# A change to a kernel

A Trainium2 kernel in Tile. Each change is traced through the code before it is run; then its result is given, and at the end why.

## The inputs

From the reference program:

~~~python
D_MODEL = 1024
BATCH = 1
SEQ = 512
DEPTH = 1
CHUNK = 64
D_CONV = 1024
CONV_WIDTH = 3
HEAD_DIM = 64
N_HEADS = 16
D_ATT = N_HEADS * HEAD_DIM
Q_BLOCK = 128
N_GROUPS = 4
EXPERTS_PER_GROUP = 8
N_EXPERTS = N_GROUPS * EXPERTS_PER_GROUP
TOP_K = 2
D_EXPERT = 512
MOE_BLOCK = 256
EPS = 1e-6
SPLITS = (D_CONV, D_CONV, D_CONV, D_ATT, D_ATT, D_ATT, N_HEADS, D_MODEL, D_MODEL)
D_IN_PROJ = sum(SPLITS)
kernel_name = "hybrid_conv_fox_hiermoe_block"
_drawn_inputs = setup_inputs
def setup_inputs(seed: int = 0) -> dict:
    key = jax.random.key(seed)
    ks = jax.random.split(key, 20)
    f32 = jnp.float32
    nrm = lambda k, shape, fan: jax.random.normal(k, shape, f32) * (fan ** -0.5)
    return {
        "x": jax.random.normal(ks[0], (BATCH, SEQ, D_MODEL), f32),
        "norm_mix_g": 1.0 + 0.02 * jax.random.normal(ks[1], (D_MODEL,), f32),
        "w_in": nrm(ks[2], (D_MODEL, D_IN_PROJ), D_MODEL),
        "conv_w": nrm(ks[3], (CONV_WIDTH, D_CONV), CONV_WIDTH),
        "conv_b": 0.01 * jax.random.normal(ks[4], (D_CONV,), f32),
        "b_forget": jax.random.uniform(ks[5], (N_HEADS,), f32, 1.0, 6.0),
        "w_conv_out": nrm(ks[6], (D_CONV, D_MODEL), D_CONV),
        "w_att_out": nrm(ks[7], (D_ATT, D_MODEL), D_ATT),
        "w_out": nrm(ks[8], (D_MODEL, D_MODEL), D_MODEL),
        "norm_ffn_g": 1.0 + 0.02 * jax.random.normal(ks[9], (D_MODEL,), f32),
        "w_router_group": nrm(ks[10], (D_MODEL, N_GROUPS), D_MODEL),
        "w_router_expert": nrm(ks[11], (N_GROUPS, D_MODEL, EXPERTS_PER_GROUP), D_MODEL),
        "w_e_gate": nrm(ks[12], (N_EXPERTS, D_MODEL, D_EXPERT), D_MODEL),
        "w_e_up": nrm(ks[13], (N_EXPERTS, D_MODEL, D_EXPERT), D_MODEL),
        "w_e_down": nrm(ks[14], (N_EXPERTS, D_EXPERT, D_MODEL), D_EXPERT),
        "norm_final_g": 1.0 + 0.02 * jax.random.normal(ks[15], (D_MODEL,), f32),
    }
def setup_inputs(seed=0):
    import zlib
    import numpy as np
    out = dict(_drawn_inputs(seed))
    spreads = {}
    factors = {'conv_b': 4.929, 'norm_final_g': 2.864}
    for name, (base, spread) in spreads.items():
        noise = np.random.default_rng([zlib.crc32(name.encode()), seed]).standard_normal(out[name].shape)
        drawn = base * np.exp(spread * noise) if base else spread * noise
        out[name] = __import__('jax').numpy.asarray(drawn.astype(out[name].dtype))
    for name, factor in factors.items():
        out[name] = (out[name] * factor).astype(out[name].dtype)
    return out
~~~

## The kernel

This version passes the check below. Parts that the changes do not touch are left out, as marked.

~~~python
import math
from contextlib import ExitStack
from itertools import islice
import numpy as np
import concourse.bass as bass
import concourse.bacc as _bacc
import concourse.tile as _tile
from concourse import bass_utils, mybir
from concourse.masks import make_identity
from concourse._compat import with_exitstack
F32 = mybir.dt.float32
F32R = mybir.dt.float32r
BF = mybir.dt.bfloat16
I32 = mybir.dt.int32
U32 = mybir.dt.uint32
AF = mybir.ActivationFunctionType
ALU = mybir.AluOpType
AX = mybir.AxisListType
PSUM = bass.MemoryType.PSUM
DRAM = bass.MemoryType.DRAM
P = 128
T = 512
D = 1024
NK = D // P
NTB = T // P
NH = 16
DH = 64
EPS = 1e-6
CW = 256
NEG = -1e30
BIG = 1 << 16
NB_B = 6
NHALF, XHALF = 5, 1
GRP = 3
GROUPS = [2] + [3] * 10
ORDER = [p + 16 * j for p in range(16) for j in range(2)]
COL_B, COL_C, COL_U = 0, 1024, 2048
COL_Q, COL_K, COL_V = 3072, 4096, 5120
COL_F, COL_GC, COL_GA = 6144, 6160, 7184
@with_exitstack
def block_kernel(ctx, tc, x, norm_mix_g, w_in, conv_w, conv_b, b_forget, w_conv_out,
# ... lines 42 to 46 left out
    const = ctx.enter_context(tc.tile_pool(name="const", bufs=1))
    dram = ctx.enter_context(tc.tile_pool(name="dram", bufs=1, space=DRAM))
    identf = const.tile([P, P], F32, name="identf")
    make_identity(nc, identf)
    identb = const.tile([P, P], BF, name="identb")
    nc.vector.tensor_copy(identb, identf)
    maskb = const.tile([P, P], BF, name="maskb")
# ... lines 54 to 56 left out
    eps_t = const.tile([P, 1], F32, name="eps_t")
    nc.vector.memset(eps_t, EPS)
    wrm = const.tile([P, P], BF, name="wrm")
    nc.vector.memset(wrm, 0.0)
    def warm(ps, n, rhs=None):
        if rhs is None:
            ps, rhs = ps.rearrange("p (a b) -> p a b", b=P), wrm.unsqueeze(1).to_broadcast([P, T // P, P])
        for _ in range(n):
            nc.tensor.matmul(ps, wrm, rhs, start=True, stop=True)
    wraw = ctx.enter_context(tc.tile_pool(name="wraw", bufs=2))
    whl = ctx.enter_context(tc.tile_pool(name="whl", bufs=NHALF))
    ph1 = ExitStack()
    hpool = ph1.enter_context(tc.tile_pool(name="hpool", bufs=1))
    psp = ph1.enter_context(tc.tile_pool(name="psp", bufs=2, space=PSUM))
    def split(src, hi, lo, eng=nc.vector):
        nc.scalar.activation(hi, src, AF.Copy)
        eng.tensor_sub(lo, src, hi.bitcast(F32))
    HK = NK // 2
    def half(name, pool=whl):
        return (pool.tile([P, HK * CW], F32R, tag="whi", name=f"whi_{name}"),
                pool.tile([P, HK * CW], F32R, tag="wlo", name=f"wlo_{name}"))
    def load_w(src, name):
        return split_w(load_raw(src, name), name)
    def load_raw(src, name):
        raw = wraw.tile([P, NK, CW], F32, tag="wraw", name=f"raw_{name}")
        nc.sync.dma_start(raw, src.rearrange("(k p) f -> p k f", p=P))
        return raw
    def split_w(raw, name):
        res = ([], [])
        for i in range(2):
            hl = [t.rearrange("p (k f) -> p k f", k=HK) for t in half(f"{name}_{i}")]
            split(raw[:, i * HK:(i + 1) * HK], hl[0], hl[1])
            for r, t in zip(res, hl):
                r.append(t)
        return res
    def blk(t, k, sl):
        return t[k // HK][:, k % HK, sl] if isinstance(t, list) else t[:, k, sl]
    def mm3(ps, lhs, rhs, lsl, rsl, mid=None):
        i = 0
        for k in range(NK):
            if k == HK and mid:
                mid()
            for a, b in ((0, 0), (0, 1), (1, 0)):
                nc.tensor.matmul(ps, blk(lhs[a], k, lsl), blk(rhs[b], k, rsl),
                                 start=i == 0, stop=i == 3 * NK - 1)
                i += 1
    hT = (hpool.tile([P, NK, T], F32R, name="hT_hi"), hpool.tile([P, NK, T], F32R, name="hT_lo"))
    def rsqrt_steps(pairs, pool):
        cs = []
        for i, (dst, ss) in enumerate(pairs):
            v, vh, y, t = (pool.tile([P, ss.shape[1]], F32, tag=f"rs_{c}{i}", name=f"rs_{c}{i}") for c in "vhyt")
# ... lines 108 to 129 left out
    def rsqrt(pairs, pool):
        for _ in rsqrt_steps(pairs, pool):
            pass
    attx = ExitStack()
    att = attx.enter_context(tc.tile_pool(name="att", bufs=2, side="right"))
    ps_s = attx.enter_context(tc.tile_pool(name="ps_s", bufs=2, space=PSUM))
    ps_t = attx.enter_context(tc.tile_pool(name="ps_t", bufs=2, space=PSUM))
    ps_o = attx.enter_context(tc.tile_pool(name="ps_o", bufs=2, space=PSUM))
    def pt_tile(a, i):
        return att.tile([P, 1408], F32R, tag=f"PT{a}{i}", name=f"PT{a}{i}", bufs=1)
    def p_tile(name):
        return att.tile([P, 1280], F32, tag="P", name=name)
    vv = {}
    def v_tiles(g):
        for j in range(2):
            vv[2 * g + j] = att.tile([P, NTB, 2, 2, DH], F32R, tag="v", name=f"v{2 * g + j}", bufs=3)
    def v_out(g, t0, ps):
        n = ps.shape[1]
        for j in range(2):
            hi, lo = (vv[2 * g + j][:, t0:t0 + n, :, a] for a in range(2))
            pj = ps[:, :, j * P:(j + 1) * P].rearrange("p t (r d) -> p t r d", r=2)
            nc.scalar.activation(hi, pj, AF.Copy)
            nc.vector.tensor_sub(lo, pj, hi.bitcast(F32))
    qk = {}
    def qk_mm(nm, pair, w, early=False):
        ps = (ps_o if early else psp).tile([P, T], F32, tag="o" if early else "proj", name=f"ps{nm}{pair}")
        j = pair % 2
        mm3(ps, w, hT, slice(j * P, (j + 1) * P), slice(0, T))
        return ps
    def qk_out(nm, pair, ps):
        if nm == "q":
            sc = 1.0 / math.sqrt(DH)
            qs = att.tile([P, 2, T], F32R, tag="q", name=f"q{pair}", bufs=3)
        else:
            kh = att.tile([P, 2, T], F32R, tag="khi", name=f"khi{pair}", bufs=3)
            kl = att.tile([P, T], F32R, tag="klo", name=f"klo{pair}", bufs=3)
# ... lines 166 to 176 left out
    def proj_qk(g):
        for nm, c0 in (("q", COL_Q), ("k", COL_K)):
            w = load_w(w_in[:, c0 + g * CW:c0 + (g + 1) * CW], f"{nm}{g}")
            for pair in (2 * g, 2 * g + 1):
                qk_out(nm, pair, qk_mm(nm, pair, w))
                yield
    NV = 4 * NK
    cols = const.tile([P, NV], F32, name="cols")
    ncd = dram.tile([NH, T], F32, name="ncd")
    with tc.tile_pool(name="s0", bufs=2) as s0:
        xs = [s0.tile([P, D], F32, name=f"xt{tb}", bufs=1) for tb in range(NTB)]
        gmix = s0.tile([P, D], F32, name="gmix", bufs=1)
        vrow = s0.tile([NV, P], F32, name="vrow", bufs=1)
        bfb = s0.tile([P, NH], F32, name="bfb", bufs=1)
        fz = s0.tile([P, NTB, NH], F32, name="fz", bufs=1)
        VW = CW + NH
        with tc.manual_schedule():
            nc.sync.dma_start(xs[0], x[0:P])
            nc.scalar.dma_start(gmix, norm_mix_g.rearrange("(o d) -> o d", o=1).to_broadcast([P, D]))
            sq0 = s0.tile([P, 1], F32, name="sq0", bufs=1)
# ... lines 197 to 216 left out
            ss = [s0.tile([P, 1], F32, name=f"ss{tb}", bufs=1) for tb in range(NTB)]
            rstd = [s0.tile([P, 1], F32, name=f"rstd{tb}", bufs=1) for tb in range(NTB)]
            psv = {}
            def square(tb):
                sq = s0.tile([P, D], F32, tag="sq", name="sq", bufs=1)
                nc.scalar.activation(sq, xs[tb], AF.Square, accum_out=ss[tb])
            def factors(*tbs):
                return rsqrt_steps([(rstd[tb], ss[tb]) for tb in tbs], s0)
            pts = {}
            def scale_x(tb, h):
                hs = slice(h * T, (h + 1) * T)
                nc.vector.scalar_tensor_tensor(xs[tb][:, hs], xs[tb][:, hs], rstd[tb], gmix[:, hs],
                                               op0=ALU.mult, op1=ALU.mult)
            def transp_x(tb):
                for k4 in range(2):
                    pt = ps_t.tile([P, 4, P], F32, tag="t", name="pt")
                    for k in range(4):
                        kk = 4 * k4 + k
                        nc.tensor.transpose(pt[:, k], xs[tb][:, kk * P:(kk + 1) * P], identf)
                    pts[k4] = pt
            def split_x(tb, k4):
                ks, ts_ = slice(4 * k4, 4 * k4 + 4), slice(tb * P, (tb + 1) * P)
                nc.scalar.activation(hT[0][:, ks, ts_], pts[k4], AF.Copy)
                nc.vector.tensor_sub(hT[1][:, ks, ts_], pts[k4], hT[0][:, ks, ts_].bitcast(F32))
            def lo_v(i):
                for eng, ks in ((nc.vector, slice(0, 2)), (nc.gpsimd, slice(2, 4))):
                    eng.tensor_sub(vw[1][i][:, ks], raws[i][:, ks], vw[0][i][:, ks].bitcast(F32))
            def v_mm(tb, i):
                if i == 0:
                    psv[tb] = (psp if tb % 2 else ps_o).tile([P, 1, VW], F32, tag="proj" if tb % 2 else "o",
                                                             name=f"psv{tb}")
                for a, b in ((0, 0), (1, 0), (0, 1)):
                    for k in range(i * HK, (i + 1) * HK):
                        nc.tensor.matmul(psv[tb][:, 0], blk(hT[a], k, slice(tb * P, (tb + 1) * P)),
                                         blk(vw[b], k, slice(0, VW)),
                                         start=k == 0 and a == b, stop=k == NK - 1 and b == 1)
            def v_end(tb):
                v_out(0, tb, psv[tb])
                nc.vector.tensor_add(fz[:, tb], psv[tb][:, 0, CW:VW], bfb)
            warm(ps_o.tile([P, T], F32, tag="o", name="pwarm0"), 20)
# ... lines 257 to 310 left out
            pv = ps_s.tile([P, T], F32, tag="s", name="pv")
# ... lines 312 to 315 left out
            az, e, e2, s, s2, acc = (s0.tile([P, NTB, NH], F32, name=f"f_{c}", bufs=1)
# ... lines 317 to 332 left out
            pf = ps_t.tile([NH, T], F32, tag="t", name="pf")
            for tb in range(NTB):
                nc.tensor.transpose(pf[:, tb * P:(tb + 1) * P], acc[:, tb], identf)
            zero = s0.tile([NH, T], F32, name="zero", bufs=1)
            nc.gpsimd.memset(zero, 0.0)
            ncum = s0.tile([NH, T], F32, name="ncum", bufs=1)
# ... lines 339 to 343 left out
    opool = ph1.enter_context(tc.tile_pool(name="opool", bufs=1))
    NSG = 3
    sgp = opool.tile([P, NSG, T], F32, name="sgp")
    def gate_units():
        for fb in range(NSG):
            if fb % 2 == 0:
                w = load_w(w_in[:, COL_GA + fb * P:COL_GA + fb * P + CW], f"ga{fb}")
            ps = psp.tile([P, T], F32, tag="proj", name=f"pga{fb}")
            mm3(ps, w, hT, slice((fb % 2) * P, (fb % 2 + 1) * P), slice(0, T))
            nc.scalar.activation(sgp[:, fb], ps, AF.Sigmoid)
            yield
    oT = (opool.tile([P, NK, T], F32R, tag="ohi", name="oT_hi"),
          opool.tile([P, NK, T], F32R, tag="olo", name="oT_lo"))
    PT_OFF = (0, 512, 896, 1152)
    PT_Q0 = (0, 128, 256, 256)
    P_OFF = (0, 128, 384, 768)
    with attx:
# ... lines 361 to 366 left out
        def proj_v(g):
            w = load_w(w_in[:, COL_V + g * CW:COL_V + (g + 1) * CW], f"v{g}")
            v_tiles(g)
            for t2 in range(2):
                ps = psp.tile([P, 2, CW], F32, tag="proj", name=f"psv{g}_{t2}")
                for j in range(2):
                    tb = 2 * t2 + j
                    mm3(ps[:, j], hT, w, slice(tb * P, (tb + 1) * P), slice(0, CW))
                v_out(g, 2 * t2, ps)
                yield
        def gen_units():
            for g in range(1, 4):
                gen = proj_qk(g)
                yield from islice(gen, 3)
                yield from proj_v(g)
                yield from gen
            yield from gate_units()
        st = {}
        def scores(h):
# ... lines 386 to 388 left out
            nct = att.tile([P, T], F32, tag="nct", name=f"nct{h}")
            nc.scalar.dma_start(nct, ncd[h:h + 1].to_broadcast([P, T]))
            Pt = p_tile(f"P{h}")
            mx = att.tile([P, NTB], F32, tag="mx", name=f"mx{h}")
            sm = att.tile([P, NTB], F32, tag="sm", name=f"sm{h}")
            for qb in range(NTB):
                kw = (qb + 1) * P
                n = max(kw, 256)
                ps = ps_s.tile([P, T], F32, tag="s", name=f"s{h}_{qb}")
# ... lines 398 to 415 left out
        def transp(h):
            Pt = st.pop(h)
            PT = PTs[h % 2]
            for kb in range(NTB):
                ps = ps_t.tile([P, T], F32, tag="t", name=f"t{h}_{kb}")
                n = (NTB - kb) * P
                for qb in range(kb, NTB):
                    nc.tensor.transpose(ps[:, (qb - kb) * P:(qb - kb + 1) * P],
                                        Pt[:, P_OFF[qb] + kb * P:P_OFF[qb] + (kb + 1) * P], identf)
                o = PT_OFF[kb] + (P if kb == 3 else 0)
                nc.scalar.activation(PT[0][:, o:o + n], ps[:, :n], AF.Copy)
                nc.vector.tensor_sub(PT[1][:, o:o + n], ps[:, :n], PT[0][:, o:o + n].bitcast(F32))
        def pvmm(h):
            pair, r = h // 2, (h % 2) * DH
            v = vv[pair]
            PT = PTs[h % 2]
            po = ps_o.tile([P, T], F32, tag="o", name=f"o{h}")
# ... lines 433 to 440 left out
            of = att.tile([P, T], F32, tag="of", name=f"of{h}", bufs=1)
# ... lines 442 to 447 left out
        def run_units(upto):
            nonlocal done
            while done < upto:
                next(units)
                done += 1
        NU = 18 + NSG
# ... lines 454 to 464 left out
    x2p = ctx.enter_context(tc.tile_pool(name="x2p", bufs=1, side="right"))
    rt = ctx.enter_context(tc.tile_pool(name="rt", bufs=1, side="right"))
    h2d = dram.tile([T, D], F32, name="h2d")
    iot512 = rt.tile([P, T], F32, name="iot512")
    iotf = iot512[:, 0:P]
    me8s = rt.tile([P, NTB, 8], F32, name="me8s")
    exs = rt.tile([P, NTB, 5], F32, name="exs")
    cnt = rt.tile([P, 32], F32, name="cnt")
    cmi = rt.tile([P, 1], I32, name="cmi")
    M12s = rt.tile([P, NTB, 2, 32], BF, name="M12s")
    A12 = rt.tile([P, NTB, 2, DH], BF, name="A12")
    rks = rt.tile([P, NTB, 2], F32, name="rks")
    rs2 = rt.tile([P, NTB], F32, name="rs2")
    gfd = rt.tile([P, 32], F32, name="gfd")
    gidx = rt.tile([P, 16], I32, name="gidx")
    xos = ExitStack()
    ps_a = xos.enter_context(tc.tile_pool(name="ps_a", bufs=2, space=PSUM, side="right"))
    mgs = ExitStack()
    mga = mgs.enter_context(tc.tile_pool(name="mga", bufs=1, side="right"))
    if True:
        mT = (mga.tile([P, NK, T], F32R, name="mT_hi"), mga.tile([P, NK, T], F32R, name="mT_lo"))
        with tc.tile_pool(name="mg", bufs=2, side="right") as mg, \
                tc.tile_pool(name="ps_m", bufs=4, space=PSUM) as ps_m:
            ioti = mg.tile([P, T], I32, tag="sg", name="ioti")
            nc.gpsimd.iota(ioti, pattern=[[1, T]], base=0, channel_multiplier=0)
            nc.vector.tensor_copy(iot512, ioti)
            m = x2p.tile([P, NK, T], F32, name="m")
            x2 = m.rearrange("p (b k) t -> p b (k t)", b=NTB)
            def gated(w_src, src, col, last):
                for c in range(D // CW):
# ... lines 495 to 502 left out
                    for j in range(2):
                        fb = 2 * c + j
                        sl = slice(j * P, (j + 1) * P)
                        if last or fb >= NSG:
                            pg = ps_m.tile([P, T], F32, tag="m", name=f"pg{col}_{fb}")
                            mm3(pg, wg, hT, sl, slice(0, T))
                            sg = mg.tile([P, T], F32, tag="sg", name=f"sg{col}_{fb}")
# ... lines 510 to 512 left out
                        py = ps_m.tile([P, T], F32, tag="m", name=f"py{col}_{fb}")
# ... lines 514 to 523 left out
            tT = (opool.tile([P, NK, T], F32R, tag="ohi", name="tT_hi"),
                  opool.tile([P, NK, T], F32R, tag="olo", name="tT_lo"))
            for c in range(D // CW):
                pcs = {}
                for nm, col in (("c", COL_C), ("u", COL_U), ("b", COL_B)):
                    w = load_w(w_in[:, col + c * CW:col + (c + 1) * CW], f"{nm}{c}")
                    for j in range(2):
                        fb = 2 * c + j
                        ps = ps_m.tile([P, T], F32, tag="m", name=f"p{nm}{fb}")
                        mm3(ps, w, hT, slice(j * P, (j + 1) * P), slice(0, T))
                        if nm == "c":
                            cs = mg.tile([P, T], F32, tag="cs", name=f"cs{fb}")
                            nc.scalar.activation(cs, ps, AF.Copy)
                            pcs[j] = cs
                        elif nm == "u":
                            zz = mg.tile([P, T + 2], F32, tag="zz", name=f"zz{fb}")
                            nc.vector.memset(zz[:, 0:2], 0.0)
                            nc.vector.tensor_mul(zz[:, 2:], ps, pcs[j])
                            acc = mg.tile([P, T], F32, tag="acc", name=f"acc{fb}")
# ... lines 543 to 545 left out
                            for i in (1, 2):
                                nc.vector.scalar_tensor_tensor(acc, zz[:, i:i + T], cw[i], acc,
                                                               op0=ALU.mult, op1=ALU.add)
                            pcs[j] = acc
                        else:
# ... lines 551 to 555 left out
        wrawb = ctx.enter_context(tc.tile_pool(name="wrawb", bufs=NB_B))
        whx = ctx.enter_context(tc.tile_pool(name="whx", bufs=XHALF))
        xtp = ctx.enter_context(tc.tile_pool(name="xtp", bufs=1))
# ... lines 559 to 561 left out
        def chunk_ap(part, n, i):
            e = ORDER[n]
            src = w_e_down[e, i * CW:(i + 1) * CW] if part == "d" else \
                (w_e_gate if part == "g" else w_e_up)[e, i * T:(i + 1) * T]
            return src.rearrange("(k p) f -> p k f", p=P)
        def chunk(part, n, i, raw=None, eng=nc.sync):
            if raw is None:
                c = nchunk[0]
                nchunk[0] += 1
                pool = early[c] if c < len(early) else late[(c - len(early)) % len(late)]
                name = f"raw_{part}{ORDER[n]}_{i}"
                raw = (moa.tile([P, NK * CW], F32, tag="X", name=name, bufs=1) if pool is None else
                       pool.tile([P, NK * CW], F32, tag="wraw", name=name))
            src = chunk_ap(part, n, i)
            v = raw.rearrange("p (k f) -> p k f", k=src.shape[1])
            eng.dma_start(v, src)
            return v
        def use_order():
            yield ("g", 0, 0)
            for n in range(33):
                if n < 32:
                    yield ("g", n, 1)
                for part in "ud" if n == 31 else "du":
                    for i in range(2):
                        if part == "d" and n > 0:
                            yield (part, n - 1, i)
                        if part == "u" and n < 32:
                            yield (part, n, i)
                if n + 1 < 32:
                    yield ("g", n + 1, 0)
        uses, loaded = list(use_order()), {}
        held = [("u", 0, 1), ("d", 0, 0), ("d", 0, 1)]
        loads = [u for u in uses if u not in held]
        def prefetch(n, eng=nc.sync):
            for _ in range(n):
                u = loads.pop(0)
                loaded[u] = chunk(*u, eng=eng)
        def load_held(us, eng=nc.sync, parts=range(2)):
            for u in us:
                if u[0] == "u":
                    loaded[u] = chunk(*u, raw=moa.tile([P, NK * CW], F32, tag="XT", name="raw_u"))
                    continue
                if u not in loaded:
                    loaded[u] = [moa.tile([P, D], F32, tag="Y", name=f"yraw{i}") if u[2] == 0 else
                                 xtp.tile([P, D], F32, tag=f"xt{i + 2}", name=f"xraw{i}") for i in range(2)]
                for i in parts:
                    eng.dma_start(loaded[u][i], chunk_ap(*u)[:, i])
        def take():
            u = uses.pop(0)
            while u not in loaded:
                prefetch(1)
            return loaded.pop(u)
        def rows(raws):
            return [raw[i] if isinstance(raw, list) else raw[:, i] for raw in raws for i in range(2)]
        nhalf = [0]
        def split_hi(raw, i, name):
            pool = whl if nhalf[0] % (NHALF + XHALF) != 1 else whx
            nhalf[0] += 1
            hl = [t.rearrange("p (k f) -> p k f", k=2) for t in half(f"{name}_{i}", pool)]
            nc.scalar.activation(hl[0], raw[:, 2 * i:2 * i + 2], AF.Copy)
            return hl
        def split_lo(raw, i, hl, eng=nc.vector):
            eng.tensor_sub(hl[1], raw[:, 2 * i:2 * i + 2], hl[0].bitcast(F32))
            return hl
        def split_half(raw, i, name, early=False):
            return split_lo(raw, i, split_hi(raw, i, name), nc.gpsimd if early else nc.vector)
        rx = xos.enter_context(tc.tile_pool(name="rx", bufs=1))
        xo_ = xos.enter_context(tc.tile_pool(name="xo", bufs=2))
        ps_b = xos.enter_context(tc.tile_pool(name="ps_b", bufs=2, space=PSUM))
        ps_c = xos.enter_context(tc.tile_pool(name="ps_c", bufs=2, space=PSUM))
        if True:
            gffn = rx.tile([P, D], F32, name="gffn")
            nc.sync.dma_start(gffn, norm_ffn_g.rearrange("(o d) -> o d", o=1).to_broadcast([P, D]))
            wr = rx.tile([P, NK, 40], F32, name="wr")
            nc.vector.memset(wr[:, :, 36:40], 0.0)
            gcol = rx.tile([P, NK], F32, name="gcol")
# ... lines 638 to 643 left out
            vhl = rx.tile([P, NTB, 2], F32, name="vhl")
            onesb = rx.tile([P, P], BF, name="onesb")
            nc.vector.memset(onesb, 1.0)
            trib = rx.tile([P, P], BF, name="trib")
            nc.gpsimd.affine_select(out=trib, in_=onesb, pattern=[[1, P]], compare_op=ALU.is_gt,
                                    fill=0.0, base=0, channel_multiplier=-1)
            gl = rx.tile([P, NTB, 5], F32, name="gl")
            sst = rx.tile([P, NTB, 4], F32, name="sst")
            pads = rx.tile([P, 40], BF, name="pads")
            nc.vector.memset(pads[:, 0:36], 0.0)
            nc.vector.memset(pads[:, 36:40], NEG / P)
            vf = rx.tile([DH, 32], F32, name="vf")
            vi = rx.tile([P, NTB], I32, name="vi")
            nc.gpsimd.iota(vi, pattern=[[P, NTB]], base=0, channel_multiplier=1)
            vs = rx.tile([P, 2, NTB], I32, name="vs")
# ... lines 659 to 663 left out
            NCH = D // CW
            x2T = [xtp.tile([P, 2, T], F32, tag=f"xt{c}", name=f"x2T{c}") for c in range(NCH)]
            def x2_block(c, tb, w, mid=None):
                cs = slice(c * CW, (c + 1) * CW)
                ps = ps_a.tile([P, CW], F32, tag="a", name=f"px{c}_{tb}")
                mm3(ps, mT, w, slice(tb * P, (tb + 1) * P), slice(0, CW), mid)
                nc.vector.tensor_add(x2[:, tb, cs], ps, x2[:, tb, cs])
                sq = xo_.tile([P, CW], F32, tag="sq", name="sq2")
                nc.scalar.activation(sq, x2[:, tb, cs], AF.Square, accum_out=sst[:, tb, c:c + 1])
            def x2_transp(c, tb):
                pt = ps_b.tile([P, 2, P], F32, tag="b", name="pt2")
                for k in range(2):
                    nc.tensor.transpose(pt[:, k], x2[:, tb, c * CW + k * P:c * CW + (k + 1) * P], identf)
                nc.scalar.activation(x2T[c][:, :, tb * P:(tb + 1) * P], pt, AF.Copy)
            def gain_rows(tb, c0, c1):
                eng = nc.gpsimd if tb >= 2 else nc.vector
                eng.tensor_mul(h2s[tb][:, c0:c1], x2[:, tb, c0:c1], gffn[:, c0:c1])
            def store_rows(tb):
                (nc.sync if tb == NTB - 1 else nc.scalar).dma_start(h2d[tb * P:(tb + 1) * P], h2s[tb])
            def norm_steps():
                ss = xo_.tile([P, NTB], F32, name="ss2", bufs=1)
                nc.vector.reduce_sum(ss, sst, axis=AX.X)
                yield
                yield from rsqrt_steps([(rs2, ss)], xo_)
            def exps():
                for tb in range(NTB):
                    nc.scalar.activation(exs[:, tb], gl[:, tb], AF.Exp, scale=rs2[:, tb:tb + 1])
            xgs = []
            pslot = ps_c.tile([DH, 64], F32, tag="slot", name="pslot", bufs=1)
            pls = {}
            def logits(tb, k0, k1):
                if tb not in pls:
                    pls[tb] = ps_c.tile([P, 40], F32, tag="pl", name=f"pl{tb}")
                if k0 == 0:
                    nc.tensor.matmul(pls[tb], onesb, pads, start=True, stop=False)
                for k in range(k0, k1):
                    nc.tensor.matmul(pls[tb], x2T[k // 2][:, k % 2, tb * P:(tb + 1) * P], wr[:, k],
                                     start=False, stop=k == NK - 1)
            def route_steps(tb):
                def small(shape, name, dt=F32):
                    return xo_.tile([P] + shape, dt, tag=name, name=f"{name}{tb}", bufs=2)
# ... lines 705 to 723 left out
                pr = ps_b.tile([P, 32], F32, tag="b", name=f"pr{tb}")
# ... lines 725 to 729 left out
                B = small([2, 2, 32], "B", BF)
# ... lines 731 to 744 left out
            def upto(gen, mark=None):
                for m in gen:
                    if mark is not None and m == mark:
                        return
            def weave(gen, mark, other):
                for m in gen:
                    if isinstance(m, str) and m == mark:
                        return
                    next(other, None)
            def load_o(c):
                return c, load_w(w_out[:, c * CW:(c + 1) * CW], f"o{c}")
            def block(o, tb):
                x2_block(o[0], tb, o[1])
# ... lines 758 to 767 left out
            def h2_tile(tb):
                h2s[tb] = xo_.tile([P, D], F32, tag="h2", name="h2")
# ... lines 770 to 780 left out
        with tc.manual_schedule():
            r = {}
            def mid0():
                x2_transp(3, 1)
                logits(0, 0, NK)
                r[0] = route_steps(0)
                upto(r[0], "rank")
# ... lines 788 to 790 left out
            def mid1():
                x2_transp(2, 2)
                upto(r[0], "slot")
                logits(1, 0, NK)
                r[1] = route_steps(1)
                upto(r[1], "rank")
# ... lines 797 to 799 left out
            def mid2():
                x2_transp(3, 2)
                upto(r[0])
                upto(r[1], "slot")
# ... lines 804 to 809 left out
            def mid3():
                x2_transp(2, 3)
                upto(r[1])
            x2_block(3, 3, o3[1], mid3)
            mgs.close()
            moa = ctx.enter_context(tc.tile_pool(name="moa", bufs=2, side="right"))
# ... lines 816 to 828 left out
            for i in range(2):
                xg = xtp.tile([P, D], F32, tag=f"xt{i}", name=f"xg{i}")
# ... lines 831 to 844 left out
            pc = ps_b.tile([P, 32], F32, tag="b", name="pc")
# ... lines 846 to 850 left out
            cmx = xo_.tile([P, 1], F32, name="cmx", bufs=1)
# ... lines 852 to 854 left out
    mo = ctx.enter_context(tc.tile_pool(name="mo", bufs=2, side="right"))
    ps_x = ctx.enter_context(tc.tile_pool(name="ps_x", bufs=2, space=PSUM))
    ps_g = ctx.enter_context(tc.tile_pool(name="ps_g", bufs=2, space=PSUM))
    ps_y = ctx.enter_context(tc.tile_pool(name="ps_y", bufs=2, space=PSUM))
    ps_k = ctx.enter_context(tc.tile_pool(name="ps_k", bufs=2, space=PSUM))
    XTs = {}
    def gather(p):
        nc.gpsimd.indirect_dma_start(
            out=xgs[p % 2], out_offset=None, in_=h2d,
            in_offset=bass.IndirectOffsetOnAxis(ap=gidx[:, p:p + 1], axis=0),
            bounds_check=T - 1, oob_is_err=False)
    def make_xT(p):
        XT = moa.tile([P, NK, 2, P], F32R, tag="XT", name=f"XT{p}")
        for k4 in range(2):
            pt = ps_x.tile([P, 4, 2, DH], F32, tag="x", name=f"pxt{p}_{k4}")
            for k in range(4):
                kk = 4 * k4 + k
                nc.tensor.transpose(pt[:, k], xgs[p % 2][:, kk * P:(kk + 1) * P], identf)
            s = slice(4 * k4, 4 * k4 + 4)
            nc.scalar.activation(XT[:, s, :, 0:DH], pt, AF.Copy)
            nc.vector.tensor_sub(XT[:, s, :, DH:P], pt, XT[:, s, :, 0:DH].bitcast(F32))
        XTs[p] = XT
    wsl = rt.tile([DH, 32], F32, name="wsl")
    rsl = rt.tile([DH, 32], F32, name="rsl")
    rsd = dram.tile([T, 1], F32, name="rsd")
    wts = rt.tile([P, 2, NTB], F32, name="wts")
    wtd = dram.tile([2 * T, 1], F32, name="wtd")
    def token_weights():
        sg = rt.tile([P, NTB], F32, name="sg")
        nc.vector.reduce_sum(sg, exs[:, :, 0:4], axis=AX.X)
        nc.vector.scalar_tensor_tensor(sg, exs[:, :, 4], 1.0, sg, op0=ALU.add, op1=ALU.mult)
        nc.vector.reciprocal(wts[:, 0], sg)
        nc.vector.tensor_mul(wts[:, 1], wts[:, 0], exs[:, :, 4])
    def slot_parts():
        w6 = mo.tile([P, 2, 3, 2, NTB], BF, name="w6", bufs=1)
        r = mo.tile([P, 2, 2, NTB], F32, name="wr_", bufs=1)
# ... lines 891 to 898 left out
        for tb in range(NTB):
            for c in range(2):
                B6 = mo.tile([P, 6, 32], BF, tag="B6", name="B6", bufs=2 * NTB)
# ... lines 902 to 905 left out
    def slot_mm(B6s):
        pw = ps_y.tile([DH, 192], F32, tag="y", name="pw")
        for i, (a, b) in enumerate(B6s):
            nc.tensor.matmul(pw, a, b, start=i == 0, stop=i == len(B6s) - 1)
        return pw
    def slot_weights_sum(pw):
        pw = pw.rearrange("p (a b e) -> p a b e", a=2, b=3)
        ws_ = mo.tile([DH, 2, 32], F32, name="ws_", bufs=1)
        nc.vector.tensor_copy(ws_, pw[:, :, 0])
        for i in (1, 2):
            nc.vector.tensor_add(ws_, ws_, pw[:, :, i])
        nc.vector.tensor_copy(rsl, ws_[:, 1])
        nc.vector.tensor_mul(wsl, ws_[:, 0], ws_[:, 1])
    ny = [0]
    def y_tile(name):
        i = ny[0] % (GRP + 2)
        ny[0] += 1
        if i == 0:
            return mo.tile([P, D], F32R, tag="Y", name=name, bufs=1)
        if i < 3:
            return xtp.tile([P, D], F32R, tag=f"xt{i + 1}", name=name)
        return moa.tile([P, D], F32R, tag="Y", name=name)
    def up_mm(ps, hl, i, XT, j):
        for k in range(2):
            for n in range(2):
                nc.tensor.matmul(ps, XT[:, 2 * i + k, j], hl[n][:, k],
                                 start=i == 0 and k == 0 and n == 0, stop=i == 3 and k == 1 and n == 1)
    def split_down(name, pool=False):
        raw = take().rearrange("p k (n t) -> p (k n) t", n=2)
        return [split_half(raw, i, name, pool and i == 0) for i in range(2)]
    def fold(ps, name):
        t = mo.tile([DH, T], F32, tag="t" + name, name="t" + name, bufs=1)
        nc.scalar.activation(t, ps[DH:P], AF.Copy)
        nc.vector.tensor_add(t, t, ps[0:DH])
        return t
    def transpose_h(h):
        hTt = mo.tile([P, 4, DH], F32, tag="hTe", name="hTe")
        pt = ps_x.tile([P, 4, DH], F32, tag="x", name="pht")
        for f in range(4):
            nc.tensor.transpose(pt[:, f], h[:, f * P:(f + 1) * P], identf[:DH, :DH])
        nc.scalar.activation(hTt, pt, AF.Copy)
        return hTt
    def down_mm(hTt, raws, n, between=None):
        py = ps_y.tile([DH, T], F32, tag="y", name="py")
        for f in range(4):
            if f == 3 and between:
                between()
            nc.tensor.matmul(py, hTt[:, f], raws[f][:, n * T:(n + 1) * T],
                             start=f == 0, stop=f == 3)
        return py
    def rows_out(Y, py, n):
        ns = slice(n * T, (n + 1) * T)
        nc.scalar.activation(Y[0:DH, ns], py, AF.Copy)
        nc.vector.tensor_sub(Y[DH:P, ns], py, Y[0:DH, ns].bitcast(F32))
    def slot_map(e, eng=nc.vector):
        S = mo.tile([P, T], F32R, tag="S", name=f"S{e}", bufs=GRP + 2)
        eng.tensor_scalar(S, iot512, gfd[:, e:e + 1], None, op0=ALU.is_equal)
        return S
    def combine_unit(group, u, pool=None):
        tb, ns = u // 2, slice(u % 2 * T, (u % 2 + 1) * T)
        pool = pool or ps_k
        ps = pool.tile([P, T], F32, tag="k" if pool is ps_k else "g", name="pk")
        for i, (S, Y) in enumerate(group):
            nc.tensor.matmul(ps, S[:, tb * P:(tb + 1) * P], Y[:, ns],
                             start=i == 0, stop=i == len(group) - 1)
        nc.vector.tensor_add(x2[:, tb, ns], ps, x2[:, tb, ns])
    def load_gfin():
        gfin = xtp.tile([P, D], F32, tag="xt0", name="gfin")
        nc.gpsimd.dma_start(gfin, norm_final_g.rearrange("(o d) -> o d", o=1).to_broadcast([P, D]))
        return gfin
    ovs = dram.tile([1024, 1], I32, name="ovs")
    eidd = dram.tile([16, 1], I32, name="eidd")
    def ov_tables():
        def tiny(name, shape, dt=F32):
            return mo.tile(shape, dt, name=name, bufs=1)
# ... lines 981 to 984 left out
        nc.vector.tensor_scalar(xt, cnt, float(DH), None, op0=ALU.is_gt)
# ... lines 986 to 1007 left out
        for tb in range(NTB):
# ... lines 1009 to 1012 left out
        nc.vector.tensor_scalar(lo, rks, float(DH), float(BIG), op0=ALU.is_lt, op1=ALU.mult)
# ... lines 1014 to 1018 left out
        for tb in range(NTB):
# ... lines 1020 to 1024 left out
    def ov_loop(novi):
# ... lines 1026 to 1029 left out
        ta, tb, *raws = [wrawb.tile([P, NK * CW], F32, tag="wraw", name=f"raw_o{i}") for i in range(4)]
        with tc.For_i(0, nov, 1) as o:
            def tiny(name, dt=F32):
                return mo.tile([DH, 1], dt, name="o_" + name, bufs=1)
            si = tiny("si", I32)
            nc.gpsimd.dma_start(si, ovs[bass.ds(o * DH, DH)])
            ei = mo.tile([1, 1], I32, name="o_ei", bufs=1)
# ... lines 1037 to 1039 left out
            nc.vector.tensor_copy(sff, si)
            nc.vector.tensor_scalar(gff, sff, float(T), -float(T), op0=ALU.is_ge, op1=ALU.mult)
            nc.vector.tensor_add(gff, gff, sff)
            nc.vector.tensor_copy(gii, gff)
            nc.vector.memset(wo, 0.0)
            nc.vector.memset(ro, 0.0)
            xo, yo = ta[:DH, 0:D], ta[:DH, D:2 * D]
            nc.vector.memset(xo, 0.0)
            nc.gpsimd.indirect_dma_start(
                out=xo, out_offset=None, in_=h2d, in_offset=bass.IndirectOffsetOnAxis(ap=gii[:, 0:1], axis=0),
                bounds_check=T - 1, oob_is_err=False)
            nc.gpsimd.indirect_dma_start(
                out=wo, out_offset=None, in_=wtd, in_offset=bass.IndirectOffsetOnAxis(ap=si[:, 0:1], axis=0),
                bounds_check=2 * T - 1, oob_is_err=False)
            nc.gpsimd.indirect_dma_start(
                out=ro, out_offset=None, in_=rsd, in_offset=bass.IndirectOffsetOnAxis(ap=gii[:, 0:1], axis=0),
                bounds_check=T - 1, oob_is_err=False)
            So = tb[:DH, 0:T]
            nc.vector.tensor_scalar(So, iot512[:DH], gff, None, op0=ALU.is_equal)
            xT = tb[:, T:2 * T].rearrange("p (k r) -> p k r", k=NK)
            for k4 in range(2):
                pt = ps_x.tile([P, 4, DH], F32, tag="x", name="pto")
                for k in range(4):
                    nc.tensor.transpose(pt[:, k], xo[:, (4 * k4 + k) * P:(4 * k4 + k + 1) * P], identf[:DH, :DH])
                nc.vector.tensor_copy(xT[:, 4 * k4:4 * k4 + 4], pt)
            def wload(src, i):
                raw = raws[i]
                h = src.shape[1] // 2
                v = raw.rearrange("p (k f) -> p k f", k=h // P)
                nc.sync.dma_start(v, src[bass.ds(er, 1), i * h:(i + 1) * h].rearrange("o (k p) f -> p (o k) f", p=P))
                return v
            gu = []
            for src in (w_e_gate, w_e_up):
                ps = ps_g.tile([P, T], F32, tag="g", name="pso")
                for i in range(2):
                    w = wload(src, i)
                    for k in range(4):
                        nc.tensor.matmul(ps[:DH], xT[:, 4 * i + k], w[:, k],
                                         start=i == 0 and k == 0, stop=i == 1 and k == 3)
                i = 2 if src is w_e_gate else 3
                t = tb[:DH, i * T:(i + 1) * T]
                nc.scalar.activation(t, ps[:DH], AF.Silu if src is w_e_gate else AF.Copy, scale=ro)
                gu.append(t)
            nc.vector.tensor_mul(gu[1], gu[1], gu[0])
            hTo = transpose_h(gu[1])
            wd = rows([wload(w_e_down, 0), wload(w_e_down, 1)])
            for n in range(2):
                py = down_mm(hTo, wd, n)
                nc.scalar.activation(yo[:, n * T:(n + 1) * T], py, AF.Copy, scale=wo)
            for i in range(NTB):
                for n in range(2):
                    ns = slice(n * T, (n + 1) * T)
                    ps = ps_k.tile([P, T], F32, tag="k", name="pko")
                    nc.tensor.matmul(ps, So[:, i * P:(i + 1) * P], yo[:, ns], start=True, stop=True)
                    nc.vector.tensor_add(x2[:, i, ns], ps, x2[:, i, ns])
    with tc.manual_schedule():
        gather(0)
# ... lines 1097 to 1101 left out
        tw = mo.tile([P, 1], F32, name="tw", bufs=1)
        nc.scalar.activation(tw, eps_t, AF.Silu)
        warm(ps_k.tile([P, T], F32, tag="k", name="pwarm"), 12,
# ... lines 1105 to 1115 left out
        prev = None
        group, full, units = [], None, []
        sizes = GROUPS[::-1]
        for n, e in enumerate(ORDER):
            j, p = n % 2, n // 2
            XT = XTs[p]
            quota = -(-len(units) // max(1, sizes[-1] - 1 - len(group))) if full else 0
            def some_units(k):
                nonlocal quota
                for _ in range(min(k, quota)):
                    combine_unit(full, units.pop(0))
                    quota -= 1
            pg = ps_g.tile([P, T], F32, tag="g", name=f"pg{e}")
# ... lines 1129 to 1147 left out
            if 0 < n < 31:
                ep = prev[0]
                Y = y_tile(f"Y{ep}")
# ... lines 1151 to 1157 left out
            if n == 0:
                raw = take()
                gs = [split_half(raw, i, f"g{ORDER[1]}a") for i in range(2)]
            a = fold(pg, "a")
            nc.scalar.activation(a, a, AF.Silu, scale=rsl[:, e:e + 1])
            some_units(1)
            if 0 < n < 31:
                py = down_mm(hTt, raws, 1)
                S = slot_map(ep)
# ... lines 1167 to 1172 left out
            if 0 < n < 31:
                raw = take()
                gs = [split_half(raw, i, f"g{ORDER[n + 1]}a") for i in range(2)]
            pu = ps_g.tile([P, T], F32, tag="g", name=f"pu{e}")
            for i in range(4):
# ... lines 1178 to 1180 left out
            if n == 31:
                raws = rows([take(), take()])
                Y = y_tile("Yk")
# ... lines 1184 to 1186 left out
            nc.vector.scalar_tensor_tensor(u, u, wsl[:, e:e + 1], a, op0=ALU.mult, op1=ALU.mult)
            some_units(8)
            if 0 < n < 31:
                group.append((S, Y))
                if len(group) == sizes[-1]:
                    assert not units
                    full, group, units = group, [], list(range(2 * NTB))
                    sizes.pop()
            last, prev = prev, (e, u)
        gfin = load_gfin()
        S, Sl = slot_map(last[0], nc.gpsimd), slot_map(prev[0], nc.gpsimd)
        ws += split_down("dl1", True)
        hl = mo.tile([P, 4, 2, DH], F32R, tag="S", name="hl", bufs=GRP + 2)
        pt = ps_x.tile([P, 4, DH], F32, tag="x", name="phl")
        def transp_l():
            for f in range(4):
                nc.tensor.transpose(pt[:, f], prev[1][:, f * P:(f + 1) * P], identf[:DH, :DH])
        py1 = down_mm(hTt, raws, 1, transp_l)
        nc.scalar.activation(hl[:, :, 0], pt, AF.Copy)
        nc.vector.tensor_sub(hl[:, :, 1], pt, hl[:, :, 0].bitcast(F32))
        rows_out(Y, py, 0)
        rows_out(Y, py1, 1)
        nc.scalar.activation(tw, eps_t, AF.Sqrt)
        group.append((S, Y))
        Y = y_tile("Yl")
        def down_l(n):
            py = (ps_y if n else ps_x).tile([P, T], F32, tag="y" if n else "x", name="pyl")
            for f in range(4):
                for b in range(2):
                    nc.tensor.matmul(py, hl[:, f].rearrange("p a d -> p (a d)"), ws[f][b][:, n],
                                     start=f == 0 and b == 0, stop=f == 3 and b == 1)
            return py
        def rows_l(py, n):
            ns = slice(n * T, (n + 1) * T)
            t = mo.tile([P, T], F32, tag="S", name="tl", bufs=GRP + 2)
            nc.scalar.activation(Y[0:DH, ns], py[0:DH], AF.Copy)
            nc.vector.tensor_sub(t[DH:P], py[0:DH], Y[0:DH, ns].bitcast(F32))
            nc.vector.tensor_add(Y[DH:P, ns], t[DH:P], py[DH:P])
        group.append((Sl, Y))
        assert not units
        os_ = [moa.tile([P, 2, D], F32, tag="XT", name=f"fo{i}") for i in range(2)]
        os_ = [o[:, i] for o in os_ for i in range(2)]
        ss = mo.tile([P, NTB, 2], F32, name="fin_ss", bufs=1)
        v, vh, rt_, y, t, r = (mo.tile([P, NTB], F32, name=f"fin_{c}", bufs=1)
                               for c in ("v", "vh", "rt", "y", "t", "r"))
        nadd = [0]
        def add(tb, h):
            hs = slice(h * T, (h + 1) * T)
            nadd[0] += 1
            combine_unit(group, 2 * tb + h, (ps_k, ps_g)[nadd[0] % 2])
            jk = mo.tile([P, T], F32, tag="S", name="jk", bufs=GRP + 2)
            nc.scalar.activation(jk, x2[:, tb, hs], AF.Square, scale=1.0 / 32, accum_out=ss[:, tb, h:h + 1])
# ... lines 1239 to 1251 left out
        def gain(tb, h):
            hs = slice(h * T, (h + 1) * T)
            nc.gpsimd.tensor_mul(os_[tb][:, hs], x2[:, tb, hs], gfin[:, hs])
        def store(tb, hs=slice(0, D)):
            nc.sync.dma_start(out[tb * P:(tb + 1) * P, hs], os_[tb][:, hs])
# ... lines 1257 to 1292 left out
    with tc.If(cmv > DH):
        ov_loop(ov_tables())
        for tb in range(NTB):
            jk = moa.tile([P, D], F32, tag="Y", name="o_jk")
            so = mo.tile([P, 1], F32, tag="o_so", name="o_so")
            nc.scalar.activation(jk, x2[:, tb], AF.Square, accum_out=so)
            rsqrt([(rs2[:, tb:tb + 1], so)], mo)
            ot = moa.tile([P, D], F32, tag="Y", name="o_out")
            nc.vector.scalar_tensor_tensor(ot, x2[:, tb], rs2[:, tb:tb + 1], gfin, op0=ALU.mult, op1=ALU.mult)
            nc.sync.dma_start(out[tb * P:(tb + 1) * P], ot)
_INS = ["x", "norm_mix_g", "w_in", "conv_w", "conv_b", "b_forget", "w_conv_out", "w_att_out", "w_out",
        "norm_ffn_g", "w_router_group", "w_router_expert", "w_e_gate", "w_e_up", "w_e_down",
        "norm_final_g"]
_OUTS = [((1, 512, 1024), "float32")]
def kernel(**inputs):
# ... lines 1308 to 1314 left out
    for name in _INS:
        a = _np.ascontiguousarray(inputs[name])
        arrays[f"in_{name}_dram"] = a
        args.append(nc.dram_tensor(f"in_{name}_dram", a.shape, _mybir.dt.from_np(a.dtype), kind="ExternalInput").ap())
    for i, (shape, dtype) in enumerate(_OUTS):
        dt = _mybir.dt.from_np(_np.dtype(dtype))
        args.append(nc.dram_tensor(f"out_{i}_dram", shape, dt, kind="ExternalOutput").ap())
# ... lines 1322 to 1326 left out
~~~

## The check

Each version is built for the chip and then run in the instruction-level simulator with its race detector on. The run must end, and the outputs must be finite and agree with the reference within bounds. A version can fail by a data race, a semaphore race, a deadlock, NaN or inf, wrong values, a read of memory that it has not written, or a refusal by the build. The simulator fills memory that was never written with NaN and refuses most reads of bytes that still belong to an earlier tile. Tile gives a tile its slot at its first write; tiles of one tag take their slots in the order in which the code first writes them, while other ready work may be reordered; a deadlock over slots is found when the kernel is built.

## Change 1, to the kernel above

~~~diff
--- before.py
+++ after.py
@@ -560,10 +560,8 @@
         late = [None] + [wrawb] * (NB_B - 1) + [wraw] * 2 + [wrawb]
         nchunk = [0]
         def chunk_ap(part, n, i):
-            e = ORDER[n]
-            src = w_e_down[e, i * CW:(i + 1) * CW] if part == "d" else \
-                (w_e_gate if part == "g" else w_e_up)[e, i * T:(i + 1) * T]
-            return src.rearrange("(k p) f -> p k f", p=P)
+            src = w_e_down if part == "d" else w_e_gate if part == "g" else w_e_up
+            return src[ORDER[n]].rearrange("(p i k) f -> i p k f", p=P, i=2)[i]
         def chunk(part, n, i, raw=None, eng=nc.sync):
             if raw is None:
                 c = nchunk[0]
@@ -677,7 +675,9 @@
                 nc.scalar.activation(x2T[c][:, :, tb * P:(tb + 1) * P], pt, AF.Copy)
             def gain_rows(tb, c0, c1):
                 eng = nc.gpsimd if tb >= 2 else nc.vector
-                eng.tensor_mul(h2s[tb][:, c0:c1], x2[:, tb, c0:c1], gffn[:, c0:c1])
+                to = h2s[tb].rearrange("t (k p) -> t p k", p=P)[:, c0 // NK:c1 // NK]
+                eng.tensor_mul(to, *(a.rearrange("t (p k) -> t p k", k=NK)
+                                     for a in (x2[:, tb, c0:c1], gffn[:, c0:c1])))
             def store_rows(tb):
                 (nc.sync if tb == NTB - 1 else nc.scalar).dma_start(h2d[tb * P:(tb + 1) * P], h2s[tb])
             def norm_steps():
@@ -938,6 +938,8 @@
         nc.scalar.activation(t, ps[DH:P], AF.Copy)
         nc.vector.tensor_add(t, t, ps[0:DH])
         return t
+    def hidden_out(out, op, *ins):
+        op(out.rearrange("t (k p) -> t p k", p=P), *(a.rearrange("t (p k) -> t p k", k=4) for a in ins))
     def transpose_h(h):
         hTt = mo.tile([P, 4, DH], F32, tag="hTe", name="hTe")
         pt = ps_x.tile([P, 4, DH], F32, tag="x", name="pht")
@@ -1066,7 +1068,8 @@
                 raw = raws[i]
                 h = src.shape[1] // 2
                 v = raw.rearrange("p (k f) -> p k f", k=h // P)
-                nc.sync.dma_start(v, src[bass.ds(er, 1), i * h:(i + 1) * h].rearrange("o (k p) f -> p (o k) f", p=P))
+                nc.sync.dma_start(v, src.rearrange("e (p i k) f -> e i p k f", p=P, i=2)[bass.ds(er, 1), i]
+                                  .rearrange("o p k f -> p (o k) f"))
                 return v
             gu = []
             for src in (w_e_gate, w_e_up):
@@ -1080,8 +1083,9 @@
                 t = tb[:DH, i * T:(i + 1) * T]
                 nc.scalar.activation(t, ps[:DH], AF.Silu if src is w_e_gate else AF.Copy, scale=ro)
                 gu.append(t)
-            nc.vector.tensor_mul(gu[1], gu[1], gu[0])
-            hTo = transpose_h(gu[1])
+            ho = xo[:, 0:T]
+            hidden_out(ho, nc.vector.tensor_mul, gu[1], gu[0])
+            hTo = transpose_h(ho)
             wd = rows([wload(w_e_down, 0), wload(w_e_down, 1)])
             for n in range(2):
                 py = down_mm(hTo, wd, n)
@@ -1184,7 +1188,10 @@
                 py = down_mm(hTt, raws, 0)
                 ws = split_down("dl0")
             u = fold(pu, "u")
-            nc.vector.scalar_tensor_tensor(u, u, wsl[:, e:e + 1], a, op0=ALU.mult, op1=ALU.mult)
+            hu = mo.tile([DH, T], F32, tag="hu", name="hu", bufs=1)
+            hidden_out(hu, lambda o, *ins: nc.vector.scalar_tensor_tensor(
+                o, ins[0], wsl[:, e:e + 1], ins[1], op0=ALU.mult, op1=ALU.mult), u, a)
+            u = hu
             some_units(8)
             if 0 < n < 31:
                 group.append((S, Y))
~~~

### Trace

1. The hunks in order.
 - `chunk_ap`: the DRAM row order for gate, up and down chunks becomes `(p i k)`. Shapes into `wraw`, `wrawb`, `X`, `XT`, `Y`, `xt*` are touched.
 - `gain_rows`: a permuted write into `h2s[tb]`, on the vector engine or gpsimd.
 - `hidden_out`: a new helper that writes `(k p)` from `(p k)`.
 - `wload` in `ov_loop`: the same row order, with a dynamic expert.
 - `ov_loop`: the product goes to `ho = xo[:, 0:T]` rather than over `gu[1]`.
 - Main loop: a new tile `hu`, `[DH, T]` F32, in pool `mo`, tag `hu`, bufs=1; `u = hu`.
 No semaphore or PSUM tag changes.

2. Do the gate and up chunks keep their shape? `src[ORDER[n]]` is [1024, 512], and `(p i k) f -> i p k f` with p=128, i=2 gives k=4. Then `[i]` is [128, 4, 512], and `v = raw.rearrange("p (k f) -> p k f", k=src.shape[1])` is [128, 4, 512], 8192 bytes per partition. For down, [512, 1024] gives k=2 and [128, 2, 1024]. `chunk_ap(*u)[:, i]` in `load_held` is [128, 1024], matching its `[P, D]` tiles. Shapes agree.

3. Which row does each partition hold? For gate and up, partition p, chunk i, slot k hold row 8p+4i+k, so with kk=4i+k it is row 8p+kk. First: p=0, kk=0 is row 0; middle: p=5, kk=3 is row 43; last: p=127, kk=7 is row 1023. The stationary side is `XT`, made from `xgs[:, kk*P:(kk+1)*P]`, so partition p, slot kk is gathered column kk*128+p. That column must hold feature 8p+kk.

4. Does `gain_rows` put it there? `to` is `(k p) -> t p k` with p=128, hence k=8, so its element (p, k) is column 128k+p. The source `(p k)` with k=8 is column 8p+k. For c0=256, c1=512, `to` covers p from 32 to 63 and the source slice starts at column 256=8·32. Column 43 lands at 3·128+5=389, which `XT` reads as p=5, kk=3. Both sides are [128, (c1-c0)/8, 8], with dim 0 as the partition. The step-8 and step-128 elements are ordinary free-dimension steps. The whole row is covered once all column ranges have run, and `store_rows` reads the whole tile. The calls themselves (with their c0, c1) are in lines not printed.

5. Does anything use `h2d` in the old order? Printed readers are `gather` and the indirect load of `xo`. The router multiplies `x2T` by `wr`, neither of which the change alters. In `ov_loop`, `xT[:, kk]` comes from `xo` block kk, so it holds feature 8p+kk, and `wload` puts row 8p+4i+k beside `xT[:, 4*i+k]`. These match.

6. Does the down product match? Down chunk i, slot k holds row 4p+2i+k, so with f=2i+k it is 4p+f. `hidden_out` writes column 128k+p from column 4p+k, and `transpose_h` takes block f, so partition p, slot f holds hidden unit 4p+f. `rows` and `split_down` both list f as 2i+k. `transp_l` transposes `prev[1]`, now `hu`, in the same blocks. The values agree at p=0, f=0 (unit 0) and p=127, f=3 (unit 511).

7. Can the write to `ho` overrun readers of `xo`? The transposes of `xo` into `pt` precede it, and Tile tracks write-after-read through the same tile `ta`. `yo` occupies columns D to 2D and is disjoint. The shape [64, 512] is fully written before `transpose_h(ho)` reads it.

8. Is one buffer enough for `hu`? `prev = (e, u)` carries it into the next trip. The old carrier was `tu`, also bufs=1, overwritten by `fold(pu, "u")`; any reader of the previous `u` therefore came ahead of that fold. The new write to `hu` comes after the same fold, so the reader is still ahead. There is no slot cycle. The out-of-place operation also avoids overlap between permuted input and output.

9. Is there room for `hu`? `[DH, T]` F32 costs 2048 bytes on every partition. The Trainium skill's SBUF page gives 224 KiB active less 16 KiB of descriptor scratch, about 208 KiB, or 212992 bytes. With tiles padded to 32 bytes, the pools live beside `mo` are:
 - `const`, printed tiles: 512+256+256+32+256+128 = 1440.
 - `wraw` 2×8192 = 16384; `whl` 5×8192 = 40960; `wrawb` 6×8192 = 49152; `whx` 8192.
 - `xtp` 4×4096 = 16384; `x2p` 16384.
 - `rt`: 2048+128+96+128+32+512+1024+32+32+128+64 = 4224, plus `wsl`, `rsl`, `wts`, `sg` at 320, giving 4544.
 - `moa`: `XT` 16384, `X` 8192, `Y` 8192, giving 32768.
 Running total: 186208.

10. `mo` without `hu`: `w6` 96, `wr_` 64, `B6` 8×384 = 3072, `ws_` 256, `Y` 4096, `ta` and `tu` 4096, `hTe` 2048, `S` 5×2048 = 10240, `tw` 32, the `fin_` tiles 224, the printed overflow scalars 224, `o_so` 64, the `rs_` tags 256. That is 24768, so the old printed total is 210976, leaving under 2 KiB for unprinted tiles. Adding 2048 gives 213024, which is slightly over the page's about 208 KiB. `ov_tables` and `slot_parts` are partly left out, and each further tile in `mo` under a new tag raises the total.

11. Could a counted pool already be closed? `wraw`, `whl`, `wrawb`, `whx`, `xtp`, `x2p`, `rt` and `moa` are all entered on `ctx`, so they live to the end. `rx`, `xo` and `mga` belong to other stacks and are not counted. The margin depends on small-tile padding and on the exact limit, but the old layout had under 2 KiB spare before unprinted tiles, and the new tile is 2 KiB.

12. Weighing: the permutations agree in every printed consumer, and lifetimes of `hu` and `ho` close. The one fault met is space, found when the pools are placed, before any run. The forecast is a refusal by the build for lack of SBUF, with the remaining doubt in the exact usable size.

Verdict before the run: the build refuses it (chance of passing: 27 in 100).

### Result

The version was refused by the build.

~~~text
ValueError: Not enough space for pool "mo" with 27.25 kb per partition, max_allocated=0 in MemoryType.SB. There was 26 kb per partition left
  Pool allocated at kernel.py:855
  line 1330, in kernel: block_kernel(tc, *args)
~~~

## Trying a fix

Steps 9 and 10 found it. Pool "mo" asks 27.25 kb per partition where 26 kb was left; tag `hu` supplies 2 kb of that, so without it 25.25 kb fits. `fold` can write `(k p)` order directly, needing no extra tile.

~~~diff
--- before.py
+++ after.py
@@ -936,6 +936,7 @@
     def fold(ps, name):
         t = mo.tile([DH, T], F32, tag="t" + name, name="t" + name, bufs=1)
-        nc.scalar.activation(t, ps[DH:P], AF.Copy)
-        nc.vector.tensor_add(t, t, ps[0:DH])
+        to = t.rearrange("t (k p) -> t p k", p=P)
+        nc.scalar.activation(to, ps[DH:P].rearrange("t (p k) -> t p k", k=4), AF.Copy)
+        nc.vector.tensor_add(to, to, ps[0:DH].rearrange("t (p k) -> t p k", k=4))
         return t
     def hidden_out(out, op, *ins):
@@ -1189,8 +1190,5 @@
                 ws = split_down("dl0")
             u = fold(pu, "u")
-            hu = mo.tile([DH, T], F32, tag="hu", name="hu", bufs=1)
-            hidden_out(hu, lambda o, *ins: nc.vector.scalar_tensor_tensor(
-                o, ins[0], wsl[:, e:e + 1], ins[1], op0=ALU.mult, op1=ALU.mult), u, a)
-            u = hu
+            nc.vector.scalar_tensor_tensor(u, u, wsl[:, e:e + 1], a, op0=ALU.mult, op1=ALU.mult)
             some_units(8)
             if 0 < n < 31:
~~~

Removing `hu` brings "mo" to 25.25 kb against 26 kb. Both `a` and `u` leave `fold` in `(k p)` order, so SiLU and the product stay elementwise and in place, and `transpose_h` still finds unit 4p+f. The adds read and write one identical pattern. The remaining risk is a left-out reader of `a` or `u` in the old order, or a second fault in the other hunks that the refusal hid. Chance of passing: 86 in 100.

The patched version passed the check.

The run confirms that the patched version builds and passes the check; it was not run on a chip. The patch cures the fault for the check, and gives up `hu` and the main loop's use of `hidden_out`. The forecast's "The adds read and write one identical pattern" holds only for `to`; the `ps[0:DH]` operand steps by 4 over p, where `to` steps by 1. No run tested the `ov_loop` hunks alone.

## Why change 1 failed

The rule that decides the case comes from the message: a pool must fit in the bytes left per partition when it is placed. A new tag gets its own slot, and its row width counts on every partition although only `DH` of them are used. Before the change the product was written in place into `tu`, the tile that `fold` already owned, so `mo` needed no further slot for it.

On a chip. The build refuses this version, so no program exists and nothing reaches a chip.

The trace in hindsight. The forecast was right, by the right cause. Steps 9 and 10 decided it: the printed tiles give 186208 + 24768 + 2048 = 213024 bytes against about 208 KiB, which is slightly over. Recounted, these sums hold.

The result settles the doubt of step 11. The message gives 26 kb left where the trace's figures give 26784 bytes (26.16 kb), and 27.25 kb needed where the printed tiles of `mo` give 26816 bytes (26.19 kb). Tiles in left-out lines, as in `ov_tables`, likely account for the gap in `mo`. The old spare was thus about 0.75 kb, inside the bound of 2 KiB.

Step 8, on the readers of the previous `u`, rested partly on left-out lines. The lifetime of `hu` was not run, and the patched version has no such tile. Its pass bears out the `(k p)` order that step 6 expects of the down product, now written by `fold`.

To carry over. When a change writes a result into a tile under a new tag instead of in place, add the tile's bytes per partition, times its bufs, to the pools alive beside it (a tile under an existing tag shares that tag's slots and adds bytes only where it is larger than the others); a tile on 64 partitions still takes its full row width from every partition.
